# A change to a kernel

A Trainium2 kernel in raw Bass. Each change is traced through the code before it is run; then its result is given, and at the end why.

## The inputs

From the reference program:

~~~python
D_MODEL = 2048
BATCH = 1
SEQ = 256
DEPTH = 1
CHUNK = 64
Q_BLOCK = 128
HEAD_DIM = 64
N_HEADS_DIFF = D_MODEL // (4 * HEAD_DIM)
N_HEADS_SB = D_MODEL // (4 * HEAD_DIM)
N_HEADS_CH = D_MODEL // (4 * HEAD_DIM)
DIFF_WIDTH = N_HEADS_DIFF * 2 * HEAD_DIM
SB_WIDTH = N_HEADS_SB * HEAD_DIM
CH_WIDTH = N_HEADS_CH * HEAD_DIM
MIX_WIDTH = DIFF_WIDTH + SB_WIDTH + CH_WIDTH
QKV_WIDTH = 3 * MIX_WIDTH
LEFT_CHUNKS = 8
BAND = (LEFT_CHUNKS + 1) * CHUNK
MAX_REL = 128
N_REL = (CHUNK - 1) + MAX_REL + 1
D_FF = 5632
CONV_WIDTH = 3
NORM_EPS = 1e-6
SUBLN_EPS = 1e-5
ROPE_THETA = 500000.0
N_MEM = 256
EPS = 1e-6
MLA_HEADS = 8
MLA_NOPE = 128
MLA_ROPE = 64
MLA_V = 128
MLA_Q_LORA = 512
MLA_KV_LORA = 256
DSA_HEADS = 8
DSA_HEAD_DIM = 128
DSA_ROT = DSA_HEAD_DIM // 4
IDX_HEADS = 16
IDX_DIM = 64
IDX_ROT = IDX_DIM // 4
TOPK_MAX = 256
X_HEADS = 4
X_HEAD_DIM = 128
D_FF_2 = 4 * D_MODEL
MIX_WIDTH_2 = MLA_HEADS * MLA_V + DSA_HEADS * DSA_HEAD_DIM
D_IN = int(sum(IN_SPLITS))
def setup_inputs(seed=0):
    out = dict(first_inputs(seed))
    for name, value in second_inputs(seed + 1).items():
        if name != "x":
            out[name + "_2"] = value
    return out
def setup_inputs(seed=0):
    import zlib
    import numpy as np
    out = dict(_drawn_inputs(seed))
    spreads = {}
    factors = {'lambda_q2': 8.0,
     'conv_b': 3.6,
     'g_mix_2': 2.753,
     'g_cq_2': 8.0,
     'g_ckv_2': 8.0,
     'g_cross_2': 8.0,
     'g_mem_2': 8.0,
     'g_mlp_2': 9.619,
     'g_final_2': 7.873}
    for name, (base, spread) in spreads.items():
        noise = np.random.default_rng([zlib.crc32(name.encode()), seed]).standard_normal(out[name].shape)
        drawn = base * np.exp(spread * noise) if base else spread * noise
        out[name] = jnp.asarray(drawn.astype(out[name].dtype))
    for name, factor in factors.items():
        out[name] = (out[name] * factor).astype(out[name].dtype)
    return out
~~~

## The kernel

This version passes the check below. Parts that the changes do not touch are left out, as marked.

~~~python
from contextlib import ExitStack
import numpy as np
import concourse.bass as bass
from concourse import mybir
F32 = mybir.dt.float32
F32R = mybir.dt.float32r
I32 = mybir.dt.int32
ALU = mybir.AluOpType
ACT = mybir.ActivationFunctionType
AX_X = mybir.AxisListType.X
P = 128
TOK = 256
TT = TOK // P
D = 2048
# ... lines 15 to 18 left out
HD = 64
NH = 8
# ... lines 21 to 34 left out
Q_SCALE = HD ** -0.5
# ... lines 36 to 46 left out
SEMAPHORES = [
# ... lines 48 to 56 left out
    "diff_dist", "diff_scored", "diff_maxed", "diff_rest", "diff_exped", "diff_combined", "diff_turned", "diff_pT",
    "diff_mixed", "diff_valued",
# ... lines 59 to 63 left out
] + [f"band_{event}" for event in ("scored", "soft", "exped", "total", "turned", "pT", "mixed", "valued")
     ] + [f"{family}_{event}" for family in ("mla", "dsa", "cross")
          for event in ("scored", "soft", "exped", "total", "scaled", "turned", "pT", "mixed", "hi", "lo")]
def columns_of(table):
    at, out = 0, {}
    for name, width in table:
        out[name] = (at, at + width)
# ... lines 71 to 76 stand in the diff
    def __init__(self, stage, source, kind, part, kts, k0, first, width, fresh):
        self.stage, self.source, self.kind, self.part = stage, source, kind, part
        self.kts, self.k0, self.first, self.width, self.fresh = kts, k0, first, width, fresh
        self.per = min(4, kts) if kind == "turned" else 2
        self.n_units = kts // self.per
        self.last = first + self.n_units - 1
        self.out_at = self.last + (LATE.get(stage, 0) if fresh else 0)
def plan_groups():
    groups = []
    seen = set()
    def add(stage, source, kind, parts, kts, k0=0, width=STRAIGHT_COLS):
        for part in parts:
            first = groups[-1].last + 1 if groups else 0
            groups.append(Group(stage, source, kind, part, kts, k0, first, width, stage not in seen))
# ... lines 91 to 142 left out
def build_program(nc, dram, out_dram):
# ... lines 144 to 171 left out
    with ctx:
# ... lines 173 to 186 left out
        banks = [ctx.enter_context(nc.psum_tensor(f"bank{i}", [P, 512], F32)) for i in range(8)]
# ... lines 188 to 190 left out
        v1 = sbuf("v1", [P, TT, D], F32, scope)
        y1 = sbuf("y1", [P, TT, D], F32, scope)
        rel = sbuf("rel", [P, NH, TOK], F32, scope)
        lams = sbuf("lams", [P, 4, HD], F32, scope)
        a1_s, a1_p, a1_pT, a1_small = softmax_buffers(scope, "a1_", 2 * TOK)
# ... lines 196 to 259 left out
        a3_small = sbuf("a3_small", [P, 4, 8], F32, scope)
        scope.close()
        act_hi2, act_lo2, h_nat2, steps2, product2, row_mlp, conv2, prod2 = mlp_buffers("2")
        token_rows = {"attn": row_attn, "ffn": row_ffn, "mem": row_mem, "cross": row_cross, "mlp": row_mlp}
        x_turned = y1[:, :, :].rearrange("p t d -> p (t d)").rearrange("p (k c) -> p k c", k=DK)
        SBW = 384
        lam_x, lam_n, neg_lam = stats[:, 8:10], stats[:, 12:14], stats[:, 11:12]
        ss1 = stats[:, 16:64]
        def const(name):
            a, b = const_at[name]
            return consts[:, a:b]
        def gain(name, k):
# ... lines 272 to 280 left out
        def key_cols(t):
            return slice(0, P) if t == 0 else slice(P, P + TOK)
        def idx_buffer(h):
            return (a2_s if h % 4 < 2 else a2_p)[:, h % 2, :]
        def token_tile(t):
            return (P, P) if t == 0 else (TOK, 0)
# ... lines 287 to 303 left out
        def turned_out(stage, tile):
            if stage == "qk":
                scale = 1.0
                if tile < 8 or 24 <= tile < 28:
                    scale = 4 * Q_SCALE
                elif 16 <= tile < 20:
                    scale = Q_SCALE
# ... lines 311 to 315 left out
            dst, scale = {"q_nope": (q_nT, -192 ** -0.5), "k_nope": (k_nT, 1.0), "kx": (kxT, 1.0),
# ... lines 317 to 345 left out
        def band_values(i, k):
            h = i // 2
            return v1[:, k, 1536 + h * HD:1536 + (h + 1) * HD]
        def band_out(i):
            h, t = i // 2, i % 2
            return y1[:, t, 1536 + h * HD:1536 + (h + 1) * HD]
# ... lines 352 to 370 left out
        def tensor_program(e):
# ... lines 372 to 438 left out
            def units(n):
                for u in range(done[0], done[0] + n):
                    g = groups[group_of[u]]
                    if g.kind != "turned":
                        e.wait_ge(s["w_lo"], u + 1)
                    if u == g.first and group_of[u] >= 2:
                        name, count = bank_out[group_of[u] - 2]
                        e.wait_ge(s[name], count)
                    if g.fresh:
                        input_landed(g, u)
                    if g.kind == "turned":
                        turned_products(u)
                        continue
                    for c in range(2):
                        product(u, c)
                done[0] += n
# ... lines 455 to 479 left out
            def spread_row(name, pairs):
# ... lines 481 to 483 left out
                e.matmul(banks[4][:, 0:TOK], const("ones"), token_rows[name][:, :],
                         start=True, stop=True).then_inc(s["row_spread"], 1)
            def turn_tiles(burst, src, tiles):
                for pair in range((tiles + 1) // 2):
# ... lines 488 to 490 left out
                    for tile in range(2 * pair, min(2 * pair + 2, tiles)):
                        for t in range(TT):
                            j = tile - 2 * pair
                            last = e.transpose(banks[4 + p % 4][:, j * TOK + t * P:j * TOK + (t + 1) * P],
                                               src[:, t, tile * P:(tile + 1) * P], const("ident"))
                    last.then_inc(s["tiled_pe"], 1)
            def diff_scores(h):
                e.wait_ge(s["rowed"], max(row_count["qk", h], row_count["qk", 8 + h]))
                if h:
                    e.wait_ge(s["diff_maxed"], 4 * h)
                else:
                    e.wait_ge(s["row_copied"], 1)
                for t in range(TT):
                    for c in range(2):
                        rows = slice(c * 64, (c + 1) * 64)
# ... lines 506 to 531 stand in the diff
                    e.wait_ge(s["diff_maxed"], 4 * NH)
                else:
                    e.wait_ge(s["sb_lin"], 6 * tile - 1)
                for half in range(2):
                    rows, bank = slice(64 * half, 64 * half + 64), banks[4 + half]
                    e.matmul(bank[:, 0:TOK], qkT[rows, 20 + tile, 0:P], qkT[rows, 16 + tile, :],
                             start=True, stop=True, skip_group_check=True)
                    e.matmul(bank[:, TOK:SBW], qkT[rows, 20 + tile, P:TOK], qkT[rows, 16 + tile, P:TOK],
                             start=True, stop=True, skip_group_check=True).then_inc(s["sb_scored"], 1)
            def sb_suffix(h):
                l, bank = a1_s[:, h % 3, 0:SBW], banks[6]
                e.wait_ge(s["sb_lin"], 3 * (h + 1))
                if h:
                    e.wait_ge(s["sb_log"], 3 * h - 2)
                else:
                    e.wait_ge(s["diff_pT"], 2 * NH)
                e.matmul(bank[:, 0:TOK], const("after"), l[:, 0:TOK], start=True, stop=True, skip_group_check=True)
                e.matmul(bank[:, P:TOK], const("ones"), l[:, TOK:SBW], start=False, stop=True, skip_group_check=True)
                e.matmul(bank[:, TOK:SBW], const("after"), l[:, TOK:SBW], start=False, stop=True,
                         skip_group_check=True).then_inc(s["sb_suffixed"], 1)
            def sb_values(h):
                d, c0, bank = a1_p[:, h % 3, 0:SBW], 1024 + h * HD, banks[7]
# ... lines 554 to 556 left out
                else:
                    e.wait_ge(s["copied"], copy_count["v", 2])
                    e.wait_ge(s["diff_valued"], 4 * NH)
                e.matmul(bank[:, 0:HD], d[:, 0:P], v1[:, 0, c0:c0 + HD], start=True, stop=True)
                e.matmul(bank[:, HD:2 * HD], d[:, P:TOK], v1[:, 0, c0:c0 + HD], start=True, stop=False)
                e.matmul(bank[:, HD:2 * HD], d[:, TOK:SBW], v1[:, 1, c0:c0 + HD],
                         start=False, stop=True).then_inc(s["sb_mixed"], 1)
            def band_scores(tile):
                if tile:
                    e.wait_ge(s["band_soft"], 3 * (4 * tile - 1) + 1)
                else:
                    e.wait_ge(s["turned_lo"], 2 * (TURNED0["y1"] + 6))
                e.wait_ge(s["rowed"], max(row_count["qk", 24 + tile], row_count["qk", 28 + tile]))
                for half in range(2):
                    rows = slice(64 * half, 64 * half + 64)
                    for t in range(TT):
# ... lines 573 to 606 stand in the diff
                if h >= 4:
                    e.wait_ge(s["idx_relued"], h - 2)
                for t in range(TT):
                    for half in range(2):
                        rows = slice(64 * half, 64 * half + 64)
                        last = e.matmul(banks[4 + (h + half) % 4][:, key_cols(t)],
                                        q_idxT[rows, h // 2, t * P:(t + 1) * P], k_idxT[rows, 0:token_tile(t)[0]],
                                        start=True, stop=True, skip_group_check=True)
                        if t == TT - 1:
                            last.then_inc(s["idx_scored"], 1)
            def mla_scores(tile):
# ... lines 618 to 622 left out
                for half in range(2):
                    for t in range(TT):
                        tokens, h = slice(t * P, (t + 1) * P), 2 * tile + half
                        e.matmul(banks[4 + half][:, key_cols(t)], q_nT[:, h, tokens], k_nT[:, h, 0:token_tile(t)[0]],
                                 start=(t == 0), stop=False, skip_group_check=True)
                for half in range(2):
                    rows = slice(64 * half, 64 * half + 64)
                    for t in range(TT):
                        tokens = slice(t * P, (t + 1) * P)
                        last = e.matmul(banks[4 + half][:, key_cols(t)], q_rT[rows, tile, tokens],
                                        krT[rows, 0:token_tile(t)[0]], start=False, stop=True, skip_group_check=True)
                    last.then_inc(s["mla_scored"], 1)
            def head_scores(family, h):
# ... lines 636 to 645 left out
                for t in range(TT):
                    out, tokens = bank[:, head_rows(family, t)], slice(t * P, (t + 1) * P)
                    if family == "dsa":
                        last = e.matmul(out, q_dT[:, h, tokens], k_dT[:, h, 0:token_tile(t)[0]], start=True, stop=True,
                                        skip_group_check=True)
                    else:
                        last = e.matmul(out, qxT[:, h, tokens], kxT[:, h, :], start=True, stop=True,
                                        skip_group_check=True)
# ... lines 654 to 663 left out
                    last = e.transpose(banks[6][:, at * P:(at + 1) * P], p[:, tile * P:(tile + 1) * P], const("ident"))
                last.then_inc(s[f"{family}_turned"], 1)
            def head_product(family, h):
                pT, bank = head_buffers(family, h)[2], values_bank(family, h)
# ... lines 668 to 673 left out
                e.matmul(bank[:, 0:TOK], head_values(family, h, 0), pT[:, 0:TOK], start=True, stop=False,
                         skip_group_check=True)
                e.matmul(bank[:, P:TOK], head_values(family, h, 1), pT[:, TOK:TOK + P], start=False, stop=True,
                         skip_group_check=True).then_inc(s[f"{family}_mixed"], 1)
            def cross_products(k):
                e.wait_ge(s["copied"], copy_count["vx", 0] - 1 + k)
                for h in range(4):
# ... lines 681 to 684 left out
                    last = e.matmul(values_bank("cross", h)[:, 0:TOK], head_values("cross", h, k),
                                    head_buffers("cross", h)[2][:, k * TOK:(k + 1) * TOK], start=(k == 0), stop=(k == 1),
                                    skip_group_check=True)
                    if k:
                        last.then_inc(s["cross_mixed"], 1)
            def attend(family, fill):
                for step in range(11):
# ... lines 692 to 700 left out
                    units(fill[step])
            e.wait_ge(s["warm_cleared"], 2)
            for _ in range(WARM):
                last = e.matmul(banks[3][:, :], lo_w[:, 3, 0:P], lo_w[:, 3, 0:512], start=True, stop=True)
            last.then_inc(s["warmed"], 1)
            units(9)
            e.wait_ge(s["consts_landed"], 16)
# ... lines 708 to 721 stand in the diff
                    sb_values(step - 3)
                if 2 <= step < NH + 2:
                    sb_suffix(step - 2)
                units((2, 2, 3, 3, 2, 3, 2, 3, 2, 3, 3)[step])
                if step < NH and step % 2 == 0:
                    sb_scores(step // 2)
            units(1)
            e.wait_ge(s["sb_valued"], 3 * NH)
            e.wait_ge(s["head_normed"], HEADS_NORMED["diff"])
            turn("y1", y1, 0, 4)
            units(1 + 1)
# ... lines 733 to 739 stand in the diff
            units(1 + 3)
            for piece in range(3):
                units(1)
# ... lines 743 to 835 left out
        def scalar_program(e):
# ... lines 837 to 839 left out
            def split_hi(u):
                if u < n_units:
# ... lines 842 to 844 left out
                    e.activation(hi_w[:, u % SPLIT_SLOTS, 0:unit_cols[u]], raw_w[:, u % RAW_SLOTS, 0:unit_cols[u]],
                                 ACT.Copy).then_inc(s["w_hi"], 1)
            def square_sum(src, col, junk):
# ... lines 848 to 850 left out
                e.activation(junk, src, ACT.Square, accum_out=token_stat(col)).then_inc(s["x_squared"], 1)
                squares[0] += 1
            def turned_group(g, n):
                for c in range(2):
                    tile, pair = 2 * g.part + c, g.part
                    out, scale = turned_out(g.stage, tile)
# ... lines 857 to 863 left out
                    e.activation(out, group_banks(n)[c][:, TOK:2 * TOK], ACT.Copy,
                                 scale=scale).then_inc(s["part_out"], 1)
                    if g.stage == "gate":
# ... lines 867 to 869 left out
                        e.activation(conv1[:, pair % 2, c], out, ACT.Identity, bias=gain("convb", tile),
                                     scale=gain("conv2", tile)).then_inc(s["conv_base"], 1)
                if g.stage == "gate":
                    e.wait_ge(s["conv_taps"], 4 * pair + 4)
                    e.activation(prod1[:, pair % 2], conv1[:, pair % 2], ACT.Tanh,
                                 scale=0.5).then_inc(s["gate_tanh"], 1)
                elif g.stage == "up1":
# ... lines 877 to 879 left out
                    e.activation(act_slot(pair, act_hi1, act_lo1)[0], prod1[:, pair % 2],
                                 ACT.Copy).then_inc(s["act_hi1_done"], 1)
                elif g.stage == "up2":
# ... lines 883 to 885 left out
                    e.activation(act_slot(pair, act_hi2, act_lo2)[0], prod2[:, pair % 2],
                                 ACT.Copy).then_inc(s["act_hi2_done"], 1)
# ... lines 888 to 891 left out
            def straight_group(g, n):
                for t in range(TT):
# ... lines 894 to 897 left out
                    if g.stage not in ADDING:
# ... lines 899 to 910 left out
                        e.activation(out, group_banks(n)[t][:, 0:g.width], ACT.Copy,
                                     scale=copied_scale(g.stage, t)).then_inc(s["copied"], 1)
# ... lines 913 to 923 left out
            def units(n):
                for u in range(done[0], done[0] + n):
                    split_hi(u + SPLIT_SLOTS - 1)
                    if u in out_at:
                        g = groups[out_at[u]]
                        (turned_group if g.kind == "turned" else straight_group)(g, out_at[u])
                done[0] += n
# ... lines 931 to 933 left out
            def turn_hi(burst, gain_name, dst, first, n, dst0=0):
                for pair in range(first, first + n):
                    p = TURNED0[burst] + pair
                    e.wait_ge(s["turned_pe"], p + 1)
                    for k in range(2):
                        kt = 2 * pair + k
                        scale = gain(gain_name, kt) if gain_name else 1.0
                        e.activation(dst[:, dst0 + kt, 0, :], banks[4 + p % 4][:, k * TOK:(k + 1) * TOK], ACT.Copy,
                                     scale=scale).then_inc(s["turned_hi"], 1)
            def turn_x(burst, piece):
                turn_hi(burst, burst, xT, 2 * piece, 2)
            def rms_squares(name, src, dst, col):
                for t in range(TT):
                    e.activation(dst[:, t, :], src[:, t, :], ACT.Square,
                                 accum_out=token_stat(col + t)).then_inc(s["rms_squared"], 1)
            def turn_tiles(burst, tiles, dst, scale=1.0):
                for pair in range((tiles + 1) // 2):
                    p, w = TILED0[burst] + pair, min(2, tiles - 2 * pair)
                    e.wait_ge(s["tiled_pe"], p + 1)
                    e.activation(dst[:, 2 * pair:2 * pair + w, :],
                                 banks[4 + p % 4][:, 0:w * TOK].rearrange("p (c t) -> p c t", c=w), ACT.Copy,
                                 scale=scale).then_inc(s["tiled"], 1)
            def fine_exp(quarters, rest, out, event):
                e.activation(out, quarters, ACT.Exp, bias=const("eighth"), scale=0.25).then_inc(s[event], 1)
                e.activation(rest, rest, ACT.Exp, bias=const("less_eighth"),
                             scale=0.25).then_inc(s[event], 1)
# ... lines 960 to 976 stand in the diff
                fine_exp(p.bitcast(I32)[:, 0:W], sc[:, 0:W], p[:, 0:W], "diff_exped")
            def diff_dist(h):
                if h >= 2:
                    e.wait_ge(s["diff_maxed"], 4 * (h - 1))
                e.activation(scaled_dist[:, h % 2, :], const("dist"), ACT.Copy,
                             scale=4 * 2.0 ** -(h + 1)).then_inc(s["diff_dist"], 1)
            def sb_values(h):
                c0 = 1024 + h * HD
                e.wait_ge(s["sb_mixed"], h + 1)
                e.activation(y1[:, :, c0:c0 + HD], banks[7][:, 0:2 * HD].rearrange("p (t c) -> p t c", t=2),
                             ACT.Copy).then_inc(s["sb_valued"], 1)
                for t in range(TT):
                    e.activation(banks[7][:, TOK + t * HD:TOK + (t + 1) * HD], banks[7][:, t * HD:(t + 1) * HD],
                                 ACT.Square, accum_out=head_ss(1, t, h)).then_inc(s["sb_valued"], 1)
            def sb_ln(h):
                l = a1_s[:, h % 3, 0:SBW]
                if h == 0:
                    e.wait_ge(s["diff_combined"], 10 * NH)
# ... lines 995 to 999 left out
                e.activation(l, l, ACT.Exp, scale=-1.0).then_inc(s["sb_ln"], 1)
                e.wait_ge(s["sb_ln"], 3 * h + 2)
                e.activation(l, l, ACT.Ln, bias=const("one")).then_inc(s["sb_ln"], 1)
            def sb_exp(h):
                l, d = a1_s[:, h % 3, 0:SBW], a1_p[:, h % 3, 0:SBW]
                e.wait_ge(s["sb_log"], 3 * (h + 1))
# ... lines 1006 to 1036 stand in the diff
                    e.wait_ge(s[f"{family}_turned"], h - 1)
                for t in range(TT):
                    keys = head_rows(family, t)
                    e.wait_ge(s[f"{family}_soft"], h + 1 if family == "cross" else 2 * h + t + 1)
# ... lines 1041 to 1043 left out
                    else:
                        e.activation(p[:, keys], sc[:, keys], ACT.Exp, bias=small[:, t:t + 1], scale=-1.0,
                                     accum_out=small[:, 2 + t:3 + t]).then_inc(s[f"{family}_exped"], 1)
            def head_turned(family, h):
# ... lines 1048 to 1053 left out
                e.activation(head_buffers(family, h)[2][:, 0:wide], banks[6][:, 0:wide],
                             ACT.Copy).then_inc(s[f"{family}_pT"], 1)
            def head_hi(family, h):
                e.wait_ge(s[f"{family}_mixed"], h + 1)
                e.activation(head_out(family, h)[:, 0, :], values_bank(family, h)[:, 0:TOK],
                             ACT.Copy).then_inc(s[f"{family}_hi"], 1)
            def attend(family, fill):
# ... lines 1061 to 1068 left out
            def turned_hi(dst, src, gain_name, piece):
                for kt in range(4 * piece, 4 * piece + 4):
                    e.activation(dst[:, kt, 0, :], src[:, kt, :], ACT.Copy,
                                 scale=gain(gain_name, kt)).then_inc(s["x_hi" if gain_name == "attn" else "mem_hi"], 1)
# ... lines 1073 to 1096 left out
            units(6)
            e.wait_ge(s["gains_landed"], 16)
            e.wait_ge(s["lam_step"], 4)
# ... lines 1100 to 1115 stand in the diff
            for step in range(NH + 3):
                if step >= 3:
                    sb_values(step - 3)
                if 1 <= step < NH + 1:
                    sb_ln(step - 1)
                if 2 <= step < NH + 2:
# ... lines 1122 to 1126 left out
            turn_hi("y1", "y1", xT, 0, 4)
            units(1 + 1)
            e.wait_ge(s["w_used"], 2 * (last_unit["v"] + 1))
# ... lines 1130 to 1136 stand in the diff
            units(3)
            e.wait_ge(s["w_used"], 2 * (last_unit["o_early"] + 1))
            for piece in range(3):
# ... lines 1140 to 1177 left out
            for h in range(IDX_HEADS):
# ... lines 1179 to 1183 left out
                e.activation(idx_buffer(h), banks[4 + h % 4][:, 0:3 * P], ACT.Relu,
                             scale=64 ** -0.5).then_inc(s["idx_relued"], 1)
# ... lines 1186 to 1248 left out
            for t in range(TT):
# ... lines 1250 to 1252 left out
                e.activation(token_stat(64), token_stat(SUMS + 4 * t + 3), ACT.Sqrt, bias=token_stat(141),
                             scale=1.0 / D).then_inc(s["root_sqrt"], 1)
# ... lines 1255 to 1257 left out
                e.activation(x[:, t, cols], x[:, t, cols], ACT.Copy,
                             scale=token_stat(t)).then_inc(s["final_scaled"], 1)
            e.wait_ge(s["final_scaled"], TT)
            e.dma_start(out_dram[P:TOK, 1024:], x[:, 1, 1024:]).then_inc(s["stored"], 16)
        def vector_program(e):
# ... lines 1263 to 1343 left out
            def units(n):
                for u in range(done[0], done[0] + n):
                    split_lo(u + SPLIT_SLOTS - 1)
                    if u in out_at:
                        g = groups[out_at[u]]
                        (turned_group if g.kind == "turned" else straight_group)(g, out_at[u])
                done[0] += n
# ... lines 1351 to 1408 left out
            def diagonal_row(name, col):
                scale = stats[:, col:col + TT].unsqueeze(2).to_broadcast([P, TT, P])
# ... lines 1411 to 1416 left out
            def turn_lo(burst, gain_name, dst, first, n, dst0=0):
                for pair in range(first, first + n):
                    p = TURNED0[burst] + pair
                    e.wait_ge(s["turned_hi"], 2 * (p + 1))
                    for k in range(2):
                        kt = 2 * pair + k
                        scale = gain(gain_name, kt) if gain_name else 1.0
# ... lines 1424 to 1445 left out
            def head_norm(name, branch, c0, w, eps):
# ... lines 1447 to 1452 left out
                for t in range(TT):
                    view = y1[:, t, c0:c0 + 8 * w].rearrange("p (h c) -> p h c", c=w)
                    scale = ss1[:, 16 * branch + 8 * t:16 * branch + 8 * t + 8].unsqueeze(2).to_broadcast([P, 8, w])
                    e.tensor_tensor(view, view, scale, ALU.mult).then_inc(s["head_normed"], 1)
            def diff_soft(i):
                h, t = i // 2, i % 2
                W, m0 = token_tile(t)
                sc, p, small = a1_s[:, i % 3, :], a1_p[:, i % 3, :], a1_small[:, i % 4]
                quarters = p.bitcast(I32)
                e.wait_ge(s["diff_dist"], h + 1)
                if i >= 3:
                    e.wait_ge(s["diff_combined"], 5 * (i - 2))
                    e.wait_ge(s["diff_turned"], i - 2)
                if i >= 4:
                    e.wait_ge(s["diff_valued"], 2 * (i - 3))
                e.wait_ge(s["diff_scored"], 4 * (h + 1))
                for c in range(2):
                    e.tensor_tensor_reduce(sc[:, c * W:(c + 1) * W], banks[4 + c][:, key_cols(t)],
                                           scaled_dist[:, h % 2, m0:m0 + W], 1.0, TAKEN, ALU.add, ALU.max,
                                           small[:, c:c + 1]).then_inc(s["diff_maxed"], 1)
                for c in range(2):
                    part = slice(c * W, (c + 1) * W)
                    e.wait_ge(s["diff_maxed"], 2 * i + c + 1)
                    e.tensor_scalar(quarters[:, part], sc[:, part], small[:, c:c + 1], -0.5,
                                    ALU.subtract, ALU.add).then_inc(s["diff_rest"], 1)
                    e.wait_ge(s["diff_rest"], 4 * i + 2 * c + 1)
                    e.scalar_tensor_tensor(sc[:, part], sc[:, part], small[:, c:c + 1], quarters[:, part],
                                           ALU.subtract, ALU.subtract).then_inc(s["diff_rest"], 1)
            def diff_combine(i):
                W, _ = token_tile(i % 2)
                sc, p, small = a1_s[:, i % 3, :], a1_p[:, i % 3, :], a1_small[:, i % 4]
                e.wait_ge(s["diff_exped"], 2 * (i + 1))
                for c in range(2):
                    part = slice(c * W, (c + 1) * W)
                    e.tensor_tensor_reduce(p[:, part], p[:, part], sc[:, part], 1.0, 0.0, ALU.mult, ALU.add,
                                           small[:, 2 + c:3 + c]).then_inc(s["diff_combined"], 1)
                e.wait_ge(s["diff_combined"], 5 * i + 2)
                e.reciprocal(small[:, 4:6], small[:, 2:4]).then_inc(s["diff_combined"], 1)
                e.wait_ge(s["diff_combined"], 5 * i + 3)
                e.scalar_tensor_tensor(small[:, 6:7], small[:, 5:6], neg_lam, small[:, 2:3],
                                       ALU.mult, ALU.mult).then_inc(s["diff_combined"], 1)
                e.wait_ge(s["diff_combined"], 5 * i + 4)
                e.scalar_tensor_tensor(p[:, 0:W], p[:, W:2 * W], small[:, 6:7], p[:, 0:W],
                                       ALU.mult, ALU.add).then_inc(s["diff_combined"], 1)
            def sb_softplus(h):
# ... lines 1498 to 1503 left out
                else:
                    e.wait_ge(s["diff_turned"], 2 * NH)
# ... lines 1506 to 1527 left out
            def band_soft(i):
                h, t = i // 2, i % 2
                W, m0 = token_tile(t)
                scores = banks[4 + h % 2][:, key_cols(t)]
                sc, p, small = a1_s[:, i % 3, 0:W], a1_p[:, i % 3, 0:W], a1_small[:, i % 4]
                quarters = p.bitcast(I32)
                e.wait_ge(s["band_scored"], 4 * (h // 2 + 1))
                if i >= 4:
                    e.wait_ge(s["band_valued"], 2 * (i - 3))
                if i == 0:
                    e.wait_ge(s["rel_masked"], NH)
                    e.wait_ge(s["sb_valued"], 3 * NH)
                if i >= 3:
                    e.wait_ge(s["band_total"], 2 * (i - 2))
                    e.wait_ge(s["band_turned"], i - 2)
                e.tensor_tensor_reduce(sc, scores, rel[:, h, m0:m0 + W], 1.0, TAKEN, ALU.add, ALU.max,
                                       small[:, 0:1]).then_inc(s["band_soft"], 1)
                e.wait_ge(s["band_soft"], 3 * i + 1)
                e.tensor_scalar(quarters, sc, small[:, 0:1], -0.5, ALU.subtract, ALU.add).then_inc(s["band_soft"], 1)
                e.wait_ge(s["band_soft"], 3 * i + 2)
                e.scalar_tensor_tensor(sc, sc, small[:, 0:1], quarters, ALU.subtract,
                                       ALU.subtract).then_inc(s["band_soft"], 1)
            def band_total(i):
                W = token_tile(i % 2)[0]
                sc, p, small = a1_s[:, i % 3, 0:W], a1_p[:, i % 3, 0:W], a1_small[:, i % 4]
                e.wait_ge(s["band_exped"], 2 * (i + 1))
                e.tensor_tensor_reduce(p, p, sc, 1.0, 0.0, ALU.mult, ALU.add,
# ... lines 1555 to 1567 stand in the diff
                e.wait_ge(s[f"{family}_scored"], 2 * (h // 2 + 1) if family == "mla" else h + 1)
                if h >= 4:
                    e.wait_ge(s[f"{family}_scaled"], 2 * (h - 3))
# ... lines 1571 to 1583 left out
            def head_scale(family, h):
                _, p, _, small = head_buffers(family, h)
# ... lines 1586 to 1709 left out
            e.wait_ge(s["rel_landed"], 16)
            for h in range(NH):
                e.scalar_tensor_tensor(rel[:, h, :], rel[:, h, :], 4.0, const("mask"),
# ... lines 1713 to 1724 stand in the diff
            for step in range(NH + 3):
                if 2 <= step < NH + 2:
                    sb_log(step - 2)
                if 1 <= step < NH + 1:
                    sb_softplus(step - 1)
                if 2 <= step < NH + 2:
                    sb_weights(step - 2)
                units((2, 2, 3, 3, 2, 3, 2, 3, 2, 3, 3)[step])
            e.wait_ge(s["sb_valued"], 3 * NH)
            head_norm("sb", 1, 1024, HD, 1e-6)
            units(1)
            turn_lo("y1", "y1", xT, 0, 4)
# ... lines 1737 to 1743 stand in the diff
            turn_lo("y1", "y1", xT, 6, 2)
            units(3)
            for piece in range(3):
# ... lines 1747 to 1805 left out
            for t in range(TT):
                W, m0 = token_tile(t)
# ... lines 1808 to 1895 left out
        def gpsimd_program(e):
            e.wait_ge(s["consts_landed"], 16)
            e.dma_start(lams[:, :, :], bass.AP(tensor=dram["lambdas"].tensor, offset=0,
                                               ap=[[0, P], [HD, 4], [1, HD]])).then_inc(s["lams_landed"], 16)
# ... lines 1900 to 1957 left out
        "y1": np.concatenate([np.tile(i["diff_subln"][0], NH), i["sb_norm"][0].ravel(), i["ch_norm"][0].ravel()]),
# ... lines 1959 to 1994 left out
~~~

## The check

Each version is built for the chip and then run in the instruction-level simulator with its race detector on. The run must end, and the outputs must be finite and agree with the reference within bounds. A version can fail by a data race, a semaphore race, a deadlock, NaN or inf, wrong values, a read of memory that it has not written, or a refusal by the build. The simulator fills memory that was never written with NaN and refuses most reads of bytes that still belong to an earlier tile.

## Change 1, to the kernel above

~~~diff
--- before.py
+++ after.py
@@ -71,6 +71,8 @@
         at += width
     return out, at
 MLA_FILL = (3, 3, 3, 3, 3, 3, 2, 2, 2, 2, 2)
+DIFF_FILL = (4, 4, 4, 4, 4, 4, 4, 4, 3, 3, 2)
+BAND_FILL = (0, 2, 2, 2, 2, 2, 2, 2, 2, 2, 1)
 DSA_FILL = (1, 1, 1, 1, 1, 1, 1, 1, 2, 2, 1)
 LATE = {"gate": 2, "kx": 2, "qx": 2, "up2": 2}
 class Group:
@@ -506,26 +508,27 @@
                         e.matmul(banks[4 + c][:, key_cols(t)], qkT[rows, h, t * P:(t + 1) * P],
                                  qkT[rows, 8 + h, 0:token_tile(t)[0]], start=True, stop=True,
                                  skip_group_check=True).then_inc(s["diff_scored"], 1)
-            def diff_turn(i):
-                W, _ = token_tile(i % 2)
-                p = a1_p[:, i % 3, :]
-                e.wait_ge(s["diff_combined"], 5 * (i + 1))
-                if i:
-                    e.wait_ge(s["diff_pT"], i)
-                for k in range(W // P):
-                    last = e.transpose(banks[6][:, k * P:(k + 1) * P], p[:, k * P:(k + 1) * P], const("ident"))
-                last.then_inc(s["diff_turned"], 1)
-            def diff_values(i):
-                h, t = i // 2, i % 2
-                kts = token_tile(t)[0] // P
-                e.wait_ge(s["diff_pT"], i + 1)
+            def diff_turn(h):
+                e.wait_ge(s["diff_combined"], 10 * (h + 1))
+                if h:
+                    e.wait_ge(s["diff_pT"], 2 * h)
+                for i in (2 * h, 2 * h + 1):
+                    W, p, a = token_tile(i % 2)[0], a1_p[:, i % 3, :], key_cols(i % 2).start
+                    for k in range(W // P):
+                        last = e.transpose(banks[6][:, a + k * P:a + (k + 1) * P], p[:, k * P:(k + 1) * P], const("ident"))
+                    last.then_inc(s["diff_turned"], 1)
+            def diff_values(h):
+                e.wait_ge(s["diff_pT"], 2 * (h + 1))
                 e.wait_ge(s["copied"], copy_count["v", h // 4])
-                if i:
-                    e.wait_ge(s["diff_valued"], 2 * i)
-                for k in range(kts):
-                    last = e.matmul(banks[7][:, 0:P], a1_pT[:, i % 2, k * P:(k + 1) * P], v1[:, k, h * P:(h + 1) * P],
-                                    start=(k == 0), stop=(k == kts - 1))
-                last.then_inc(s["diff_mixed"], 1)
+                if h:
+                    e.wait_ge(s["diff_valued"], 4 * h)
+                for t in range(TT):
+                    kts = token_tile(t)[0] // P
+                    for k in range(kts):
+                        last = e.matmul(banks[7][:, t * P:(t + 1) * P], a1_pT[:, t, k * P:(k + 1) * P],
+                                        v1[:, k, h * P:(h + 1) * P], start=(k == 0), stop=(k == kts - 1),
+                                        skip_group_check=True)
+                    last.then_inc(s["diff_mixed"], 1)
             def sb_scores(tile):
                 e.wait_ge(s["rowed"], max(row_count["qk", 20 + tile], row_count["qk", 16 + tile]))
                 if tile == 0:
@@ -573,34 +576,37 @@
                         e.matmul(banks[4 + half][:, key_cols(t)], qkT[rows, 24 + tile, t * P:(t + 1) * P],
                                  qkT[rows, 28 + tile, 0:token_tile(t)[0]], start=True, stop=True,
                                  skip_group_check=True).then_inc(s["band_scored"], 1)
-            def band_turn(i):
-                W, p = token_tile(i % 2)[0], a1_p[:, i % 3, :]
-                e.wait_ge(s["band_total"], 2 * i + 1)
-                if i:
-                    e.wait_ge(s["band_pT"], i)
-                for k in range(W // P):
-                    last = e.transpose(banks[6][:, k * P:(k + 1) * P], p[:, k * P:(k + 1) * P], const("ident"))
-                last.then_inc(s["band_turned"], 1)
-            def band_product(i):
-                kts, pT = token_tile(i % 2)[0] // P, a1_pT[:, i % 2, :]
-                e.wait_ge(s["band_pT"], i + 1)
-                if i:
-                    e.wait_ge(s["band_valued"], 2 * i)
+            def band_turn(h):
+                e.wait_ge(s["band_total"], 4 * h + 3)
+                if h:
+                    e.wait_ge(s["band_pT"], 2 * h)
+                for i in (2 * h, 2 * h + 1):
+                    W, p, a = token_tile(i % 2)[0], a1_p[:, i % 3, :], key_cols(i % 2).start
+                    for k in range(W // P):
+                        last = e.transpose(banks[6][:, a + k * P:a + (k + 1) * P], p[:, k * P:(k + 1) * P], const("ident"))
+                    last.then_inc(s["band_turned"], 1)
+            def band_product(h):
+                e.wait_ge(s["band_pT"], 2 * (h + 1))
+                if h:
+                    e.wait_ge(s["band_valued"], 4 * h)
                 else:
                     e.wait_ge(s["copied"], copy_count["v", 3])
-                for k in range(kts):
-                    last = e.matmul(banks[7][:, 0:HD], pT[:, k * P:(k + 1) * P], band_values(i, k),
-                                    start=(k == 0), stop=(k == kts - 1))
-                last.then_inc(s["band_mixed"], 1)
-            def band_heads(fill):
-                for step in range(20):
-                    if step >= 4:
-                        band_product(step - 4)
-                    if 3 <= step < 19:
-                        band_turn(step - 3)
-                    units(fill[step])
-                    if step < 16 and step % 4 == 0:
-                        band_scores(step // 4)
+                for t in range(TT):
+                    kts = token_tile(t)[0] // P
+                    for k in range(kts):
+                        last = e.matmul(banks[7][:, t * HD:(t + 1) * HD], a1_pT[:, t, k * P:(k + 1) * P],
+                                        band_values(2 * h + t, k), start=(k == 0), stop=(k == kts - 1),
+                                        skip_group_check=True)
+                    last.then_inc(s["band_mixed"], 1)
+            def band_heads():
+                for step in range(NH + 3):
+                    if step >= 3:
+                        band_product(step - 3)
+                    if 2 <= step < NH + 2:
+                        band_turn(step - 2)
+                    units(BAND_FILL[step])
+                    if step < NH and step % 2 == 0:
+                        band_scores(step // 2)
             def idx_scores(h):
                 if h == 0:
                     e.wait_ge(s["tiled"], TILED0["q_r"])
@@ -708,14 +714,14 @@
             spread_row("attn", TURNED0["y1"])
             units(3)
             units(13)
-            for step in range(20):
-                if step >= 4:
-                    diff_values(step - 4)
-                if 3 <= step < 19:
-                    diff_turn(step - 3)
-                units(2)
-                if step < 16 and step % 2 == 0:
-                    diff_scores(step // 2)
+            for step in range(NH + 3):
+                if step >= 3:
+                    diff_values(step - 3)
+                if 2 <= step < NH + 2:
+                    diff_turn(step - 2)
+                units(DIFF_FILL[step])
+                if step < NH:
+                    diff_scores(step)
             units(1)
             for step in range(NH + 3):
                 if step >= 3:
@@ -733,7 +739,7 @@
             e.wait_ge(s["head_normed"], HEADS_NORMED["sb"])
             turn("y1", y1, 4, 2)
             units(1)
-            band_heads([0] + [1] * 19)
+            band_heads()
             units(1)
             e.wait_ge(s["head_normed"], HEADS_NORMED["band"])
             turn("y1", y1, 6, 2)
@@ -960,17 +966,17 @@
             def diff_values(i):
                 h, t = i // 2, i % 2
                 scale = a1_small[:, i % 4, 4:5]
+                out = banks[7][:, t * P:(t + 1) * P]
                 e.wait_ge(s["diff_mixed"], i + 1)
-                e.activation(y1[:, t, h * P:(h + 1) * P], banks[7][:, 0:P], ACT.Copy,
-                             scale=scale).then_inc(s["diff_valued"], 1)
-                e.activation(banks[7][:, TOK:TOK + P], banks[7][:, 0:P], ACT.Square, scale=scale,
+                e.activation(y1[:, t, h * P:(h + 1) * P], out, ACT.Copy, scale=scale).then_inc(s["diff_valued"], 1)
+                e.activation(banks[7][:, TOK + t * P:TOK + (t + 1) * P], out, ACT.Square, scale=scale,
                              accum_out=head_ss(0, t, h)).then_inc(s["diff_valued"], 1)
             def diff_turn(i):
                 W, _ = token_tile(i % 2)
                 e.wait_ge(s["diff_turned"], i + 1)
                 if i >= 2:
                     e.wait_ge(s["diff_mixed"], i - 1)
-                e.activation(a1_pT[:, i % 2, 0:W], banks[6][:, 0:W], ACT.Copy).then_inc(s["diff_pT"], 1)
+                e.activation(a1_pT[:, i % 2, 0:W], banks[6][:, key_cols(i % 2)], ACT.Copy).then_inc(s["diff_pT"], 1)
             def diff_exp(i):
                 W, sc, p = 2 * token_tile(i % 2)[0], a1_s[:, i % 3, :], a1_p[:, i % 3, :]
                 e.wait_ge(s["diff_rest"], 4 * (i + 1))
@@ -1006,31 +1012,37 @@
                 fine_exp(l.bitcast(I32), d, l, "sb_exped")
             def band_valued(i):
                 t, h, scale = i % 2, i // 2, a1_small[:, i % 4, 2:3]
+                out = banks[7][:, t * HD:(t + 1) * HD]
                 e.wait_ge(s["band_mixed"], i + 1)
                 e.wait_ge(s["band_total"], 2 * (i + 1))
-                e.activation(band_out(i), banks[7][:, 0:HD], ACT.Copy, scale=scale).then_inc(s["band_valued"], 1)
-                e.activation(banks[7][:, TOK:TOK + HD], banks[7][:, 0:HD], ACT.Square, scale=scale,
+                e.activation(band_out(i), out, ACT.Copy, scale=scale).then_inc(s["band_valued"], 1)
+                e.activation(banks[7][:, TOK + t * HD:TOK + (t + 1) * HD], out, ACT.Square, scale=scale,
                              accum_out=head_ss(2, t, h)).then_inc(s["band_valued"], 1)
             def band_turned(i):
                 W = token_tile(i % 2)[0]
                 e.wait_ge(s["band_turned"], i + 1)
                 if i >= 2:
                     e.wait_ge(s["band_mixed"], i - 1)
-                e.activation(a1_pT[:, i % 2, 0:W], banks[6][:, 0:W], ACT.Copy).then_inc(s["band_pT"], 1)
+                e.activation(a1_pT[:, i % 2, 0:W], banks[6][:, key_cols(i % 2)], ACT.Copy).then_inc(s["band_pT"], 1)
             def band_exp(i):
                 W = token_tile(i % 2)[0]
                 sc, p = a1_s[:, i % 3, 0:W], a1_p[:, i % 3, 0:W]
                 e.wait_ge(s["band_soft"], 3 * (i + 1))
                 fine_exp(p.bitcast(I32), sc, p, "band_exped")
-            def band_heads(fill):
-                for step in range(20):
-                    if step >= 4:
-                        band_valued(step - 4)
-                    if 3 <= step < 19:
-                        band_turned(step - 3)
-                    if 2 <= step < 18:
-                        band_exp(step - 2)
-                    units(fill[step])
+            def band_heads():
+                for step in range(NH + 3):
+                    if step >= 3:
+                        band_valued(2 * step - 6)
+                        band_valued(2 * step - 5)
+                    if 2 <= step < NH + 2:
+                        band_turned(2 * step - 4)
+                        band_turned(2 * step - 3)
+                    n = min(1, BAND_FILL[step])
+                    units(n)
+                    if 1 <= step < NH + 1:
+                        band_exp(2 * step - 2)
+                        band_exp(2 * step - 1)
+                    units(BAND_FILL[step] - n)
             def head_exp(family, h):
                 sc, p, _, small = head_buffers(family, h)
                 if h >= 2 and family != "cross":
@@ -1100,16 +1112,21 @@
             e.preload_act_table_set(EXPS)
             fine_exp(lam_n.bitcast(I32), lam_x, lam_n, "lam_exped")
             units(1 + 13)
-            for step in range(20):
-                if step >= 4:
-                    diff_values(step - 4)
-                if 3 <= step < 19:
-                    diff_turn(step - 3)
-                if 2 <= step < 18:
-                    diff_exp(step - 2)
-                units(2)
-                if step < 16 and step % 2 == 0:
-                    diff_dist(step // 2)
+            for step in range(NH + 3):
+                if step >= 3:
+                    diff_values(2 * step - 6)
+                    diff_values(2 * step - 5)
+                if 2 <= step < NH + 2:
+                    diff_turn(2 * step - 4)
+                    diff_turn(2 * step - 3)
+                n = min(2, DIFF_FILL[step])
+                units(n)
+                if 1 <= step < NH + 1:
+                    diff_exp(2 * step - 2)
+                    diff_exp(2 * step - 1)
+                units(DIFF_FILL[step] - n)
+                if step < NH:
+                    diff_dist(step)
             root("diff", ss1[:, 0:16], 16)
             units(1)
             e.preload_act_table_set(EXPS)
@@ -1130,7 +1147,7 @@
             turn_hi("y1", "y1", xT, 4, 2)
             units(1)
             e.preload_act_table_set(EXPS)
-            band_heads([0] + [1] * 19)
+            band_heads()
             root("band", ss1[:, 32:48], 16)
             units(2)
             turn_hi("y1", "y1", xT, 6, 2)
@@ -1555,13 +1572,17 @@
                                        small[:, 1:2]).then_inc(s["band_total"], 1)
                 e.wait_ge(s["band_total"], 2 * i + 1)
                 e.reciprocal(small[:, 2:3], small[:, 1:2]).then_inc(s["band_total"], 1)
-            def band_heads(fill):
-                for step in range(20):
-                    if 1 <= step < 17:
-                        band_soft(step - 1)
-                    if 2 <= step < 18:
-                        band_total(step - 2)
-                    units(fill[step])
+            def band_heads():
+                for step in range(NH + 3):
+                    if 1 <= step < NH + 1:
+                        band_soft(2 * step - 2)
+                        band_soft(2 * step - 1)
+                    n = min(1, BAND_FILL[step])
+                    units(n)
+                    if 1 <= step < NH + 1:
+                        band_total(2 * step - 2)
+                        band_total(2 * step - 1)
+                    units(BAND_FILL[step] - n)
             def head_soft(family, h):
                 sc, _, _, small = head_buffers(family, h)
                 bank, event = banks[4 + h % 2], f"{family}_soft"
@@ -1713,12 +1734,16 @@
                                        ALU.mult, ALU.add).then_inc(s["rel_masked"], 1)
                 units(1)
             units(4)
-            for step in range(20):
-                if 1 <= step < 17:
-                    diff_soft(step - 1)
-                if 2 <= step < 18:
-                    diff_combine(step - 2)
-                units(2)
+            for step in range(NH + 3):
+                if 1 <= step < NH + 1:
+                    diff_soft(2 * step - 2)
+                    diff_soft(2 * step - 1)
+                n = min(2, DIFF_FILL[step])
+                units(n)
+                if 1 <= step < NH + 1:
+                    diff_combine(2 * step - 2)
+                    diff_combine(2 * step - 1)
+                units(DIFF_FILL[step] - n)
             e.wait_ge(s["diff_valued"], 4 * NH)
             head_norm("diff", 0, 0, 2 * HD, 1e-5)
             units(1)
@@ -1737,7 +1762,7 @@
             units(1 + 1)
             turn_lo("y1", "y1", xT, 4, 2)
             units(1)
-            band_heads([0] + [1] * 19)
+            band_heads()
             e.wait_ge(s["band_valued"], 4 * NH)
             head_norm("band", 2, 1536, HD, 1e-6)
             units(2)
~~~

### Trace

1. The hunks in order.
- `DIFF_FILL` and `BAND_FILL` are added: 11 entries each.
- PE `diff_turn(h)`: both query tiles go into `banks[6]`, at columns 0:128 and 128:384, with one `diff_turned` increment per tile.
- PE `diff_values(h)`: both tiles go into `banks[7]`, at columns 0:128 and 128:256, with one `diff_mixed` increment per tile.
- PE `band_turn(h)` and `band_product(h)`: the same shape on banks 6 and 7, with `band_turned` and `band_mixed`. `band_heads()` now has 11 steps.
- PE main loop: 11 steps, one head of scores per step.
- ACT `diff_values(i)`, `diff_turn(i)`, `band_valued(i)`, `band_turned(i)`: they read columns by tile, and the square junk goes to `TOK + t * P` or `TOK + t * HD`.
- ACT and DVE loops: two tiles per step, with the fill split around exp and combine.

2. Fill counts. `DIFF_FILL` sums to 8·4+3+3+2 = 40, and the old loop ran 20·2 = 40. `BAND_FILL` sums to 0+9·2+1 = 19, and the old list held 19. All three engines run the same totals, because `n` plus the remainder equals the entry. Closed.

3. Does the new order of waits deadlock in the diff phase?
- At step s, PE runs `diff_values(s-3)`, which needs `diff_pT` ≥ 2(s-2). ACT has reached 2s-4 by its step s-1.
- PE then runs `diff_turn(s-2)`, which needs `diff_combined` ≥ 10(s-1). DVE reaches that in step s-1. It also needs `diff_pT` ≥ 2(s-2), already met.
- DVE `diff_soft(2s-1)` needs `diff_turned` ≥ 2s-3, and PE gives 2s-2 at step s before its fill. It needs `diff_valued` ≥ 4s-8. ACT `diff_values(2s-5)` at step s brings that to 4s-8.
- PE `diff_scores(s)` needs `diff_maxed` ≥ 4s, which comes from `diff_soft(2s-1)` at DVE step s.
- First trip: at step 0 PE issues scores 0 and ACT issues dist 0; at step 1 DVE does tiles 0 and 1. Tiles below 3 take no slot wait.
- Middle trip, s=5: `diff_soft(9)` needs turned ≥ 7, and PE `diff_turn(3)` brings it to 8.
- Last trip, s=10: only `diff_values(7)` runs, needing `diff_pT` ≥ 16, which ACT reaches at step 9.
No cycle appears in the printed lines.

4. Are rows and values ready in time? `diff_scores(h)` used to follow 4h+2 fill units and now follows 4h+4. Head 4's `diff_values` used to follow 24 units and now follows 28. The waits on `rowed` and `copied` stay. No wait asks for a unit later than before.

5. Are the three slots of `a1_s` and `a1_p` still enough with two tiles per step? Tile i reuses the slot of i-3. `e.wait_ge(s["diff_combined"], 5 * (i - 2))` and `e.wait_ge(s["diff_turned"], i - 2)` cover the last reads of tile i-3. For i=3, `diff_turned` ≥ 1 holds after tile 0 is turned at PE step 2. `a1_small` has four slots, covered by `diff_valued` ≥ 2(i-3). `a1_pT` slot i%2 is covered by `diff_mixed` ≥ i-1. These bytes are ordered.

6. The band waits. `band_turn(h)` waits for `band_total` ≥ 4h+3, which is 2(2h+1)+1, the weighted product of the second tile. `band_scores(tile)` at step 2·tile needs `band_soft` ≥ 3(4·tile-1)+1, met at DVE step 2·tile after `band_turn(2·tile-2)`. The order closes as in step 3.

7. Do the accumulation groups in bank 7 harm each other? Tile 0 is one matmul with `start=True, stop=True`. Tile 1's `start=True` clears the bank's written bits, but nothing later accumulates onto tile 0, and data is not cleared. Tile 1's second matmul adds on its own columns. Values survive, and each column read has been written.

8. Can ACT touch bank 6 while PE still writes it? Take head 0. PE issues the transpose of tile 0 into `banks[6][:, 0:128]`, then `last.then_inc(s["diff_turned"], 1)`, giving 1. With no wait in between it goes on to two transposes of tile 1 into `banks[6][:, 128:384]`, giving 2. ACT `diff_turn(0)` waits `e.wait_ge(s["diff_turned"], i + 1)`, that is 1, and then reads `banks[6][:, key_cols(0)]`. Nothing in that wait covers tile 1's transposes. The other wait, on `diff_mixed`, applies only for i ≥ 2 and concerns earlier products. So the ACT read of bank 6 and the two PE writes to bank 6, on the same partitions, are unordered. The bytes are disjoint. The Trainium skill's PSUM page states that a different address in the same bank and quadrant still collides, and that the guard must be by bank and quadrant rather than by address. In the old code one `diff_turned` count stood for the whole content of the bank, and the next transpose waited for `diff_pT` ≥ i. That per-tile wait went with the removed block.

9. Is there another fence that delays ACT? Before `diff_turn(0)`, ACT at step 2 has only fill units and `diff_exp` from step 1 behind it, and PE needs `diff_combined` ≥ 10, which follows those exps. ACT therefore tends to be already waiting when count 1 arrives, just as PE starts tile 1's transposes. The overlap is likely in time as well as unordered.

10. Bank 7 has the same shape. PE raises `diff_mixed` to 2h+1 after tile 0's matmul and immediately issues tile 1's two matmuls into columns 128:256. ACT `diff_values(2h)` wakes at 2h+1, reads columns 0:128, and then writes the square into columns 256:384 of the same bank. Both accesses are unordered against tile 1's matmuls. `band_turned` and `band_mixed` repeat both patterns.

11. Do other accesses of the kernel follow bank granularity? `diff_soft` waits for `diff_scored` ≥ 4(h+1), all four matmuls over banks 4 and 5, before its first read. `idx_scores` increments only at `t == TT - 1`. `turn_lo` waits for both ACT reads of a bank, 2(p+1). These waits hold a bank until the other engine is done with it; the new per-tile increments do not.

12. Weighing. Counts, slots, values and deadlock close. The unordered PE writes beside ACT accesses in bank 6, met first at head 0's `diff_turn`, do not close; bank 7 follows at step 3. The forecast is a PSUM bank conflict. The remaining doubt is whether the detector judges by bank or by bytes, since the bytes themselves are disjoint.

Verdict before the run: it fails with a data race (chance of passing: 14 in 100).

### Result

The version failed with a data race.

~~~text
PsumBankConflict: PSUM bank conflict (core 0): Activation READ(bank6) and the earlier PE WRITE(bank6) both use PSUM bank 6, partitions 0-31, and nothing orders them: the earlier instruction is PE instruction #520 and engine Activation is only synchronized with PE instructions through #518.
Prior Instruction I-11632 :  PE Matmult out=[dt.float32@bank6_set+256:[[512, 128], [1, 128]]] in=[dt.float32@consts_set:[[1315, 128], [1, 128]], dt.float32@a1_p_set+640:[[1536, 128], [1, 128]]] start_tensor_calc=True stop_tensor_calc=True is_transpose=True tile_size=(128, 128) tile_position=(0, 0)  update:S[diff_turned]++1
Current Instruction I-1877 : ACT Activation wait:S[diff_turned]>=1 out=[dt.float32@a1_pT_set:[[512, 128], [1, 128]]] in=[dt.float32@bank6_set:[[512, 128], [1, 128]], 0, 1, 0] func=ActivationFunctionType.Copy  update:S[diff_pT]++1
~~~

## Trying a fix

Step 8 found it: `#518` is tile 0's transpose, and `#520`, at `bank6_set+256`, is tile 1's last, uncovered by `diff_turned>=1`. Step 10 names the siblings. ACT's four waits must cover both tiles; PE's per-tile increments can stay, because DVE's slot waits count them.

~~~diff
--- before.py
+++ after.py
@@ -968,5 +968,5 @@
                 scale = a1_small[:, i % 4, 4:5]
                 out = banks[7][:, t * P:(t + 1) * P]
-                e.wait_ge(s["diff_mixed"], i + 1)
+                e.wait_ge(s["diff_mixed"], 2 * (h + 1))
                 e.activation(y1[:, t, h * P:(h + 1) * P], out, ACT.Copy, scale=scale).then_inc(s["diff_valued"], 1)
                 e.activation(banks[7][:, TOK + t * P:TOK + (t + 1) * P], out, ACT.Square, scale=scale,
@@ -974,5 +974,5 @@
             def diff_turn(i):
                 W, _ = token_tile(i % 2)
-                e.wait_ge(s["diff_turned"], i + 1)
+                e.wait_ge(s["diff_turned"], 2 * (i // 2 + 1))
                 if i >= 2:
                     e.wait_ge(s["diff_mixed"], i - 1)
@@ -1014,5 +1014,5 @@
                 t, h, scale = i % 2, i // 2, a1_small[:, i % 4, 2:3]
                 out = banks[7][:, t * HD:(t + 1) * HD]
-                e.wait_ge(s["band_mixed"], i + 1)
+                e.wait_ge(s["band_mixed"], 2 * (h + 1))
                 e.wait_ge(s["band_total"], 2 * (i + 1))
                 e.activation(band_out(i), out, ACT.Copy, scale=scale).then_inc(s["band_valued"], 1)
@@ -1021,5 +1021,5 @@
             def band_turned(i):
                 W = token_tile(i % 2)[0]
-                e.wait_ge(s["band_turned"], i + 1)
+                e.wait_ge(s["band_turned"], 2 * (i // 2 + 1))
                 if i >= 2:
                     e.wait_ge(s["band_mixed"], i - 1)
~~~

ACT now touches banks 6 and 7 only after PE has written both tiles, and PE's next head already waits for `diff_pT`, `diff_valued` and their band twins at full heads. PE raises both counts of a pair with no wait on ACT between them, so no deadlock arises there. Totals stay the same. The remaining risk is a second fault that the early stop hid, likely only in the shifted fill units or left-out lines. Chance of passing: 85 in 100.

The patched version passed the check.

The run confirms that four waits together pass; no run tested the bank 7 or band waits alone, and the patched version was not run on a chip. The patch cures the fault: ACT's four waits now cover both tiles, and PE's next head already waits for ACT's reads. Given up is ACT's work on tile 0 beside PE's on tile 1, which the shared bank forbids. The forecast's "touches banks 6 and 7 only after" holds for the diff and band heads; `sb_values` uses bank 7 under `sb_mixed`. The forecast's reason for keeping the per-tile increments holds only for `diff_turned` and `band_turned`: `diff_mixed` and `band_mixed` are counted by ACT's waits for a free `a1_pT` slot, `i - 1`, and not by DVE's slot waits.

## Why change 1 failed

The Trainium skill's PSUM page gives the rule: guard by bank and quadrant, not by address. Before the change `if i: e.wait_ge(s["diff_pT"], i)` stood before each tile's transposes, so ACT's previous copy was over. A chip would be harmed if the accesses overlap: the page reports `PSUM_COLLISION` and wrong data for a TensorE write against a ScalarE read.

The trace in hindsight. Steps 8 and 10 decided it, and both hold. One false step: step 9, "has only fill units and `diff_exp` from step 1 behind it"; `diff_dist(0)` and `diff_dist(1)` are issued before that point too, by `if step < NH: diff_dist(step)`. They carry no wait for h below 2, so the conclusion stands. Step 12's doubt is settled: for ACT against PE in one PSUM bank, the detector judges by bank and partitions, not by bytes. Step 10's bank 7 fault was not reached by the failing run; the patched version lacks it, since the `diff_mixed` and `band_mixed` waits became `2 * (h + 1)`.

To carry over. When two tiles that used to pass through a PSUM bank one after the other are packed into it together, check that each access by another engine is ordered against every write to the same bank and quadrant, not only against the writes to its own columns. Either the other engine waits for the last of those writes, or the writer waits for that access before it writes there again.
